# A change to a kernel

A Trainium2 kernel in raw Bass. Each change is traced through the code before it is run; then its result is given, and at the end why.

## The inputs

From the reference program:

~~~python
D_MODEL = 1024
BATCH = 1
SEQ = 512
DEPTH = 1
CHUNK = 64
MEM_LEN = 256
NORM_EPS = 1e-6
GN_EPS = 1e-5
LRU_W = 512
LRU_BLOCKS = 8
LRU_BW = LRU_W // LRU_BLOCKS
CONV_W = 4
LRU_C = 8.0
CA_HEADS = 8
CA_HD = 64
CA_PREV = 8
CA_BAND = (CA_PREV + 1) * CHUNK
REL_CLIP = 128
RET_HEADS = 8
RET_HD = 64
RET_VD = 64
DIFF_HEADS = 4
DIFF_HD = 64
DIFF_VD = 2 * DIFF_HD
Q_BLOCK = 128
MX_HEADS = 4
MX_HD = 128
N_GROUPS = 4
EXP_PER_GROUP = 8
N_EXPERTS = N_GROUPS * EXP_PER_GROUP
TOP_K = 2
D_EXPERT = 512
MOE_BLOCK = 256
N_BRANCH = 4
BRANCH_W = 512
SPLIT_WIDTHS = (
    LRU_W, LRU_W,
    CA_HEADS * CA_HD, CA_HEADS * CA_HD, CA_HEADS * CA_HD,
    RET_HEADS * RET_HD, RET_HEADS * RET_HD, RET_HEADS * RET_VD, RET_HEADS * RET_VD,
    DIFF_HEADS * 2 * DIFF_HD, DIFF_HEADS * 2 * DIFF_HD, DIFF_HEADS * DIFF_VD,
    N_BRANCH * D_MODEL,
)
IN_COLS = sum(SPLIT_WIDTHS)
kernel_name = "hybrid_lru_chunkattn_retention_diffattn_hmoe"
~~~

The reference program's inputs, by name, type and shape:

~~~text
x: float32 [1, 512, 1024]
mem: float32 [1, 256, 1024]
norm_mix: float32 [1, 1024]
w_in: float32 [1, 1024, 10240]
conv_w: float32 [1, 4, 512]
conv_b: float32 [1, 512]
lru_wa: float32 [1, 8, 64, 64]
lru_ba: float32 [1, 512]
lru_wx: float32 [1, 8, 64, 64]
lru_bx: float32 [1, 512]
lru_lambda: float32 [1, 512]
ca_rel_bias: float32 [1, 8, 257]
diff_lambda: float32 [1, 4, 64]
diff_subln: float32 [1, 128]
w_branch: float32 [1, 4, 512, 1024]
w_out: float32 [1, 1024, 1024]
norm_mem: float32 [1, 1024]
mem_norm: float32 [1024]
w_mq: float32 [1, 1024, 512]
w_mk: float32 [1, 1024, 512]
w_mv: float32 [1, 1024, 512]
w_mo: float32 [1, 512, 1024]
norm_ffn: float32 [1, 1024]
w_group: float32 [1, 1024, 4]
b_group: float32 [1, 4]
w_router: float32 [1, 1024, 32]
b_router: float32 [1, 32]
w1: float32 [1, 32, 1024, 512]
w3: float32 [1, 32, 1024, 512]
w2: float32 [1, 32, 512, 1024]
final_norm: float32 [1024]
~~~

## The kernel

This version passes the check below. Parts that the changes do not touch are left out, as marked.

~~~python
from contextlib import ExitStack
import numpy as np
import concourse.bass as bass
from concourse import mybir
F32 = mybir.dt.float32
F32R = mybir.dt.float32r
U32 = mybir.dt.uint32
I32 = mybir.dt.int32
ALU = mybir.AluOpType
ACT = mybir.ActivationFunctionType
AX_X = mybir.AxisListType.X
P = 128
D = 1024
N = 512
# ... lines 15 to 17 left out
T = N // P
BW = 512
KB = BW // P
HD = 64
HEADS = 8
# ... lines 23 to 26 left out
PER_GROUP = 8
# ... lines 28 to 32 left out
GN_EPS = 1e-5
# ... lines 34 to 36 left out
LOGITS = GROUPS + EXPERTS
# ... lines 38 to 46 left out
BQ0, BK0, CQ0, CK0, DQ0, DK0 = (KB * i for i in range(6))
# ... lines 48 to 56 left out
class Steps:
    def __init__(self, eng, sem):
        self.eng, self.sem, self.n = eng, sem, 0
    def after(self, ins):
        self.n += 1
        ins.then_inc(self.sem, 1)
        self.eng.wait_ge(self.sem, self.n)
def trunk(nc, a, out):
    stack = ExitStack()
    with stack:
        held = []
        def sem(name):
            held.append(nc.alloc_semaphore(name=name))
            return held[-1]
# ... lines 71 to 74 left out
        def sbuf(ctx, name, shape, dt=F32):
            return ctx.enter_context(nc.sbuf_tensor(name, shape, dt))
# ... lines 77 to 82 left out
        x_at = -(-nc.sbuf_base // 32) * 32
# ... lines 84 to 95 left out
        def rms_transposed(ctx, pfx, src, tiles, gain, dst, first=None, keep=None, gain_row=None):
            s_ss, s_ms, s_sq, s_rinv, s_xn = (sem(f"{pfx}_{n}") for n in ("ss", "ms", "sq", "rinv", "xn"))
            s_tp, s_ev = [sem(f"{pfx}_tp{i}") for i in range(2)], [sem(f"{pfx}_ev{i}") for i in range(2)]
            s_hi = sem(f"{pfx}_hi")
            with ExitStack() as c:
# ... lines 101 to 110 left out
                def _(act):
                    for st in range(tiles + 1):
# ... lines 113 to 119 left out
                        if st:
                            act.wait_ge(s_ms, st)
                            nc.scalar.activation(ss[:, st - 1:st], ss[:, st - 1:st], ACT.Sqrt).then_inc(s_sq, 1)
                    act.wait_ge(s_start, first.ready)
                    if isinstance(dst, tuple):
                        for k in range(KD):
                            act.wait_ge(s_tp[k % 2], k // 2 + 1)
                            nc.scalar.activation(dst[0][:, k, :], ps[k % 2][:, 0:tiles * P], ACT.Copy,
                                                 scale=gain[:, k:k + 1]).then_inc(s_hi, 1)
# ... lines 129 to 131 left out
                    for k in range(1, KD, 2):
                        act.wait_ge(s_tp[1], k // 2 + 1)
                        nc.scalar.activation(dst[:, k, :], ps[1][:, 0:tiles * P], ACT.Copy,
                                             scale=1.0 if gain is None else gain[:, k:k + 1]
                                             ).then_inc(s_ev[1], 1)
                @block.vector
                def _(dve):
                    if gain_row is not None:
                        dve.wait_ge(s_start, first.ready)
                    for st in range(tiles + 1):
# ... lines 142 to 145 left out
                        if st:
                            t = st - 1
                            dve.wait_ge(s_sq, st)
                            nc.vector.reciprocal(ss[:, t:st], ss[:, t:st]).then_inc(s_rinv, 1)
# ... lines 150 to 156 left out
                    if isinstance(dst, tuple):
                        for k in range(KD):
                            dve.wait_ge(s_hi, k + 1)
                            nc.vector.scalar_tensor_tensor(dst[1][:, k, :], ps[k % 2][:, 0:tiles * P],
                                                           gain[:, k:k + 1], dst[0][:, k, :].bitcast(F32),
                                                           ALU.mult, ALU.subtract).then_inc(s_ev[k % 2], 1)
# ... lines 163 to 188 left out
        zR = nc.alloc_sbuf_tensor_at("zR", [P, 6 * KB, N], F32R, offset=z_at)
        m_hi = nc.alloc_sbuf_tensor_at("m_hi", [P, KD, N], F32R, offset=z_at)
        v_at = -(-nc.sbuf_base // 32) * 32
        vtok = sbuf(mix, "vtok", [P, 3, T, BW])
        ax, ag = (nc.alloc_sbuf_tensor_at(n, [P, KB, N], F32, offset=v_at + KB * N * 4 * j)
                  for j, n in enumerate(("ax", "ag")))
        ya_hi, ya_lo = (nc.alloc_sbuf_tensor_at(n, [P, KB, N], F32R, offset=v_at + KB * N * 4 * j)
                        for j, n in enumerate(("ya_hi", "ya_lo")))
        sq = nc.alloc_sbuf_tensor_at("lru_sq", [P, KB, N], F32, offset=v_at + KB * N * 4 * 2)
        m_at = -(-nc.sbuf_base // 32) * 32
# ... lines 199 to 205 stand in the diff
        def piece_of(n):
            if n < MIX_PIECES:
                return a["w_mix"][n].rearrange("(p k) n -> p k n", k=KD), CHUNK_W
            if n < OUT0:
                return a["w_gb"][n - MIX_PIECES], UNIT
# ... lines 211 to 221 left out
        def hi_weights(act, n):
            w = piece_of(n)[1]
            act.wait_ge(w_seen[n % 2], 16 * (n // 2 + 1))
            nc.scalar.copy(w_hi[n % 2][:, 0:w], w_raw[n % 2][:, 0:w]).then_inc(w_himade, 1)
        def lo_weights(dve, n):
            w = piece_of(n)[1]
            dve.wait_ge(w_himade, n + 1)
            nc.vector.tensor_tensor(w_lo[n % 2][:, 0:w], w_raw[n % 2][:, 0:w], w_hi[n % 2][:, 0:w].bitcast(F32),
                                    ALU.subtract).then_inc(w_split, 1)
        with ExitStack() as c:
            p_b = [nc.alloc_sbuf_tensor_at(f"b_p{i}", [P, N], F32, offset=x_at + 2048 * i) for i in range(4)]
# ... lines 233 to 240 stand in the diff
            o_d = [nc.alloc_sbuf_tensor_at(f"d_o{i}", [P, T, P], F32, offset=m_at + 2048 * (5 + i)) for i in range(2)]
            sq_d = nc.alloc_sbuf_tensor_at("d_sq", [P, T, P], F32, offset=m_at + 2048 * 7)
            xc, tr = (nc.alloc_sbuf_tensor_at("lru_" + n, [P, KB, N], F32, offset=x_at + 8192 * j)
                      for j, n in enumerate(("xc", "tr")))
            ti = ax
            bias = [nc.alloc_sbuf_tensor_at(f"rel_bias{i}", [P, N], F32, offset=m_at + 2048 * i) for i in range(4)]
            decay = [nc.alloc_sbuf_tensor_at(f"decay{i}", [P, N], F32, offset=m_at + 2048 * (4 + i)) for i in range(4)]
            alibi = nc.alloc_sbuf_tensor_at("alibi", [P, DIFF_HEADS, N], F32, offset=m_at)
            xn = nc.alloc_sbuf_tensor_at("xn1", [P, T, D], F32, offset=m_at)
            junk = nc.alloc_sbuf_tensor_at("junk1", [P, D], F32, offset=top - T * BW * 4)
            memT = [nc.alloc_sbuf_tensor_at(f"memT{j}", [P, KD, MEM], F32R, offset=z_at + 2048 * (CQ0 + 4 * j))
                    for j in range(2)]
            junk_m = nc.alloc_sbuf_tensor_at("junk_m", [P, D], F32, offset=z_at + 2048 * DQ0)
            xn2 = nc.alloc_sbuf_tensor_at("xn2", [P, T, D], F32, offset=z_at + 2048 * DQ0)
            junk2 = nc.alloc_sbuf_tensor_at("junk2", [P, D], F32, offset=top - T * BW * 4)
            pT_m = [nc.alloc_sbuf_tensor_at(f"m_pT{h}", [P, MT, N], F32, offset=z_at + 2048 * DQ0 + 4096 * h)
                    for h in range(MX_HEADS)]
            kT = nc.alloc_sbuf_tensor_at("m_kT", [P, MX_HEADS, MEM], F32, offset=v_at + 16384)
            vm = nc.alloc_sbuf_tensor_at("m_v", [P, MT, BW], F32, offset=v_at + 16384 + 4096)
            qT = nc.alloc_sbuf_tensor_at("m_qT", [P, MX_HEADS, N], F32, offset=m_at)
            o_m = [nc.alloc_sbuf_tensor_at(f"m_oT{j}", [P, MX_HEADS, N], F32R, offset=(m_at + 8192, v_at)[j])
                   for j in range(2)]
            p_m = [nc.alloc_sbuf_tensor_at(f"m_p{i}", [P, MEM], F32, offset=v_at + 8192 + 1024 * i) for i in range(3)]
            tg = [sbuf(c, f"tg{b}", [P, N]) for b in range(2)]
            wa_sb, wx_sb = (sbuf(c, n, [P, KB, P]) for n in ("wa_sb", "wx_sb"))
# ... lines 266 to 272 stand in the diff
            sums, sums_m, sums2 = (sbuf(c, n, [P, T]) for n in ("sums", "sums_m", "sums2"))
            nmax_m, rsum_m = (sbuf(c, "m_" + n, [P, MX_HEADS * T]) for n in ("nmax", "rsum"))
            pz = [psum(c, f"pz{j}") for j in range(2)]
            pa = [psum(c, f"pa{j}") for j in range(6)]
            ps_s, ps_c, ps_y = pa[0:2], pa[0:4], pa[5]
            ps_tb, ps_ob = pa[2:4], pa[4]
            ps_t, ps_o = pa[2], pa[3:5]
            ps_r, ps_i = pa[0:2], pa[2:4]
            ps_w = [pa[0:4], [pz[0], pz[1], pa[4], pa[5]]]
            z_mm, z_act, z_dve = sem("z_mm"), sem("z_act"), sem("z_dve")
            g_gate, g_tanh, g_unit, g_mul, g_sum, g_hi, g_lo, o_mm, o_x, x_back, m_in = (
                sem("g_" + n) for n in ("gate", "tanh", "unit", "mul", "sum", "mhi", "mlo", "omm", "ox", "x", "mem"))
            b_in = [sem(f"b_in{i}") for i in range(4)]
# ... lines 286 to 293 stand in the diff
            l_w, l_xc, l_g, l_act, l_e, l_sp, l_in, l_th, l_ge, l_sq, l_y, l_hi, l_lo = (
                sem("l_" + n) for n in ("w", "xc", "g", "act", "e", "sp", "inner", "tanh", "ge", "sq", "y", "yhi",
                                        "ylo"))
            x1_ss, x1_ms, x1_sq, x1_ri, x1_xn, x1_tp, x1_hi, x1_lo = (
                sem("x1_" + n) for n in ("ss", "ms", "sq", "ri", "xn", "tp", "hi", "lo"))
            mm_ss, mm_ms, mm_sq, mm_xn, mm_tp, mm_hi, mm_lo = (
                sem("mm_" + n) for n in ("ss", "ms", "sq", "xn", "tp", "hi", "lo"))
            x2_ss, x2_ms, x2_sq, x2_xn, x2_tp, x2_hi, x2_lo = (
                sem("x2_" + n) for n in ("ss", "ms", "sq", "xn", "tp", "hi", "lo"))
            e_s, e_mx, e_exp, e_nrm, e_t, e_pT, e_o, e_ohi, e_olo, e_mm, e_x = (
                sem("m_" + n) for n in ("s", "mx", "exp", "nrm", "t", "pT", "o", "ohi", "olo", "mm", "x"))
            s_ident, s_small, s_rows = (sem("in_" + n) for n in ("ident", "small", "rows"))
            s_dve = sem("mix_dve")
            SC_M = float(P) ** -0.5
            U_M = MX_HEADS * T
            GELU_C, GELU_S = 0.044715, float(np.sqrt(2.0 / np.pi))
# ... lines 310 to 316 stand in the diff
            C_AT, D_AT, G_AT = 18, 4 * 9 + 18, 4 * 18
            FIRST_STEP = 6
            K0, K1, Q0, Q1, V0, V1 = range(6)
            block = c.enter_context(nc.Block())
# ... lines 321 to 331 left out
            def wait_over(eng, q, n):
                if n > 0:
                    eng.wait_ge(q, n)
            def z_out(n, j):
                g, b = divmod(n, 2)
# ... lines 337 to 342 stand in the diff
            def mem_out(c_, j):
                if c_ in (K0, K1):
                    return kT[:, 2 * (c_ - K0) + j, :], pz[j][:, 0:MEM]
                if c_ in (Q0, Q1):
                    return qT[:, 2 * (c_ - Q0) + j, :], pz[j][:]
                return vm[:, j, (c_ - V0) * CW:(c_ - V0 + 1) * CW], pz[j][:, 0:CW]
            def by_head(o):
                return o.rearrange("p (e t d) -> p t e d", e=2, t=T)
# ... lines 351 to 363 left out
            def _(pool):
                def load_bias(h):
                    pool.dma_start(bias[h % 4][:], a["rel_tiles"][h]).then_inc(b_in[h % 4], 16)
                def mask(h):
                    pool.wait_ge(b_in[h % 4], 16 * (h // 4 + 1))
# ... lines 369 to 374 stand in the diff
                for h in range(4):
                    load_decay(h)
                pool.dma_start(wa_sb[:], a["wa_bd"].rearrange("t c d -> c t d")).then_inc(l_w, 16)
                pool.dma_start(wx_sb[:], a["wx_bd"].rearrange("t c d -> c t d")).then_inc(l_w, 16)
                for h in range(4):
                    mask(h)
                for h in range(4, HEADS):
# ... lines 382 to 386 left out
                for h in range(4, HEADS):
                    pool.wait_ge(c_p, 2 * T * ((h - 4) // 2 + 1))
                    load_decay(h)
                pool.wait_ge(c_y, KB)
# ... lines 391 to 397 left out
            def _(pe):
# ... lines 399 to 401 left out
                def mix_beat(n, q):
                    b, j, half = n % 2, q // 2, q % 2
                    if half == 0:
                        if j == 0:
                            pe.wait_ge(w_split, n + 1)
                        wait_over(pe, (z_act, z_dve)[j], n)
                    if n // 2 in TOK:
                        at = (2 * j + half) * P
                        for k in range(KD):
                            wh, wl = (w[b][:, k * CW:(k + 1) * CW] for w in (w_hi, w_lo))
                            for m, (hp, wp) in enumerate(((hT_hi, wh), (hT_hi, wl), (hT_lo, wh))):
                                last = nc.tensor.matmul(pz[j][:, half * CW:(half + 1) * CW], hp[:, k, at:at + P], wp,
# ... lines 414 to 423 left out
                def unit_beat(u, q):
                    b = u % 2
                    if q == 0:
# ... lines 427 to 429 left out
                        else:
                            pe.wait_ge(z_act, MIX_PIECES)
# ... lines 432 to 443 left out
                    if u % KD == 0:
                        pe.wait_ge((b_lo, c_lo, d_lo, l_lo)[u // KD], KB)
                    y_hi, y_lo = Y_OF[u // KD]
                    for k in range(KB):
                        o = (KD + k) * P
                        hi, lo = w_hi[b][:, o:o + P], w_lo[b][:, o:o + P]
                        for m, (yp, wp) in enumerate(((y_hi, hi), (y_hi, lo), (y_lo, hi))):
                            last = nc.tensor.matmul(pz[1][:], wp, yp[:, k, :],
                                                    start=(k == 0 and m == 0), stop=(k == KB - 1 and m == 2))
                    last.then_inc(g_unit, 1)
                def y_turn(src, k):
                    for t in range(T):
                        last = nc.tensor.transpose(ps_y[:, t * P:(t + 1) * P], src[k % 2][:, t, :], ident[:])
                    return last
# ... lines 458 to 461 left out
                def step_b(s):
                    if s < U_B // 2:
                        k, t = divmod(s, T)
                        wait_over(pe, b_min, 2 * s)
                        for e in range(2):
                            lo = e * HD
                            nc.tensor.matmul(ps_s[e][:, 0:(t + 1) * P],
                                             zT[lo:lo + HD, BQ0 + k, t * P:(t + 1) * P],
                                             zT[lo:lo + HD, BK0 + k, 0:(t + 1) * P],
# ... lines 471 to 477 left out
                    if 0 <= s - 2 < U_B // 2:
                        u = s - 2
                        k, t = divmod(u, T)
                        if t == 0:
                            wait_over(pe, b_o, k)
                        for e in range(2):
                            pe.wait_ge(b_pT, 2 * u + e + 1)
                            o = (e * T + t) * HD
                            for b in range(t + 1):
                                last = nc.tensor.matmul(ps_ob[:, o:o + HD], pT_b[e][:, b * P:(b + 1) * P],
                                                        vtok[:, BV, b, (2 * k + e) * HD:(2 * k + e + 1) * HD],
                                                        start=(b == 0), stop=(b == t))
                            last.then_inc(b_pv, 1)
                    k, r = divmod(s - 6, T)
                    if r == 0 and 0 <= k < KB:
                        pe.wait_ge(b_o, k + 1)
# ... lines 494 to 506 stand in the diff
                            pe.wait_ge(b_pT, U_B)
                        for j in (2 * r, 2 * r + 1):
                            wait_over(pe, c_p, 2 * (k * T + j) - 2)
                            for e in range(2):
                                lo = e * HD
                                nc.tensor.matmul(ps_c[2 * (j % 2) + e][:, 0:N - j * P],
                                                 zT[lo:lo + HD, CK0 + k, j * P:(j + 1) * P],
                                                 zT[lo:lo + HD, CQ0 + k, j * P:N],
                                                 start=True, stop=True).then_inc(c_s, 1)
                    k, r = divmod(s - 2, 2)
# ... lines 517 to 533 stand in the diff
                        h, t = divmod(s, T)
                        if s == 0:
                            pe.wait_ge(c_p, HEADS * T)
                        for m in range(2):
                            wait_over(pe, d_min, 2 * (s - 1) + m + 1)
                            nc.tensor.matmul(ps_s[m][:, 0:(t + 1) * P],
                                             zT[m * HD:(m + 1) * HD, DQ0 + h, t * P:(t + 1) * P],
                                             zT[m * HD:(m + 1) * HD, DK0 + h, 0:(t + 1) * P],
# ... lines 542 to 546 left out
                        p_turn(ps_t, p_d[u % 3][0], u % T + 1).then_inc(d_t, 1)
                    if 0 <= s - 3 < U_D:
                        u = s - 3
                        h, t = divmod(u, T)
                        pe.wait_ge(d_pT, u + 1)
# ... lines 552 to 558 stand in the diff
                            last = nc.tensor.matmul(ps_o[h % 2][:, t * P:(t + 1) * P], pT_d[u % 2][:, b * P:(b + 1) * P],
                                                    vtok[:, DV, b, h * P:(h + 1) * P], start=(b == 0), stop=(b == t))
                        last.then_inc(d_pv, 1)
                    h, r = divmod(s - 9, 4)
                    if r == 0 and 0 <= h < DIFF_HEADS:
# ... lines 564 to 566 left out
                        else:
                            pe.wait_ge(c_lo, KB)
                        y_turn(o_d, h).then_inc(d_tp, 1)
# ... lines 570 to 587 left out
                def mem_beat(c_, q):
                    b, j, half, z = c_ % 2, q // 2, q % 2, MIX_PIECES + c_
                    if half == 0:
                        if j == 0:
                            pe.wait_ge(w_split, MEM0 + c_ + 1)
                        if c_ == K0:
                            pe.wait_ge(o_x, T + j + 1)
                        else:
                            pe.wait_ge((z_act, z_dve)[j], z)
                    for k in range(half * 4, half * 4 + 4):
                        if c_ == Q0 and j == 0:
# ... lines 599 to 628 left out
                def values(h):
                    pe.wait_ge(e_pT, MT * (h + 1))
                    if h < 2:
                        pe.wait_ge((z_act, z_dve)[h], MIX_PIECES + V1 + 1)
# ... lines 633 to 704 left out
                for g in range(2 * T):
                    t, half = divmod(g, 2)
                    wait_over(pe, e_x, g - 3)
                    for k in range(KB):
# ... lines 709 to 712 left out
                        at = k % 2 * D + half * BW
                        wh, wl = (w[k // 2][:, at:at + BW] for w in (w_hi, w_lo))
# ... lines 715 to 719 left out
            def _(act):
# ... lines 721 to 725 left out
                def empty(n):
                    act.wait_ge(z_mm, 2 * n + 1)
                    dst, src = z_out(n, 0)
                    if n < 2:
                        nc.scalar.activation(dst, src, ACT.Copy, scale=SC).then_inc(z_act, 1)
                    else:
                        nc.scalar.copy(dst, src).then_inc(z_act, 1)
                def y_hi(s_tp, s_hi, at, k):
                    act.wait_ge(s_tp, k + 1)
                    nc.scalar.copy(zR[:, at + k, :], ps_y[:]).then_inc(s_hi, 1)
                def step_b(s):
                    if s < U_B // 2:
                        k, t = divmod(s, T)
                        w = (t + 1) * P
                        for e in range(2):
                            p, at = p_b[2 * (s % 2) + e][:, 0:w], (2 * k + e) * T + t
                            act.wait_ge(b_min, 2 * s + e + 1)
                            nc.scalar.activation(p, p, ACT.Exp, scale=-1.0, bias=nmax_b[:, at:at + 1],
                                                 accum_out=rsum_b[:, at:at + 1]).then_inc(b_exp, 1)
                    k, r = divmod(s - 6, T)
                    if r == 0 and 0 <= k < KB:
                        y_hi(b_tp, b_hi, BQ0, k)
                def step_c(s):
                    k, r = divmod(s, 2)
                    if r == 0 and 0 <= k < KB:
# ... lines 751 to 765 stand in the diff
                        for m in range(2):
                            act.wait_ge(d_min, 2 * s + m + 1)
                            nc.scalar.activation(p_d[s % 3][m][:, 0:w], p_d[s % 3][m][:, 0:w], ACT.Exp, scale=-1.0,
                                                 bias=nmax_d[:, m, s:s + 1],
                                                 accum_out=rsum_d[:, m, s:s + 1]).then_inc(d_exp, 1)
                    h, r = divmod(s - 7, 4)
                    if r == 0 and 0 <= h < DIFF_HEADS:
                        m = ms[:, h * T:(h + 1) * T]
                        act.wait_ge(d_v, h + 1)
                        nc.scalar.activation(m, m, ACT.Sqrt).then_inc(d_sq, 1)
                    h, r = divmod(s - 9, 4)
                    if r == 0 and 0 <= h < DIFF_HEADS:
                        y_hi(d_tp, d_hi, DQ0, h)
                def decay_terms():
                    nc.scalar.activation(sp_lam[:, 0, :], lru_lam, ACT.Abs).then_inc(l_e, 1)
                    act.wait_ge(l_e, 1)
                    nc.scalar.activation(sp_lam[:, 1, :], sp_lam[:, 0, :], ACT.Exp, scale=-1.0).then_inc(l_e, 1)
                    act.wait_ge(d_lam, 1)
                    nc.scalar.activation(lam[:, 0:2], lam[:, 0:2], ACT.Exp).then_inc(d_le, 1)
                def gelu_tanh(t):
                    act.wait_ge(l_in, t + 1)
                    nc.scalar.activation(tr[:, t, :], tr[:, t, :], ACT.Tanh, scale=GELU_S).then_inc(l_th, 1)
                def gates_tanh(t):
# ... lines 789 to 792 left out
                    nc.scalar.activation(tr[:, t, :], ps_r[t % 2][:], ACT.Tanh, scale=0.5,
                                         bias=sp_lam[:, 2, t:t + 1]).then_inc(l_act, 1)
                    nc.scalar.activation(ti[:, t, :], ps_i[t % 2][:], ACT.Tanh, scale=0.5,
                                         bias=sp_lam[:, 3, t:t + 1]).then_inc(l_act, 1)
                    act.wait_ge(l_act, 3 * t + 2)
                    nc.scalar.activation(tr[:, t, :], tr[:, t, :], ACT.Tanh, scale=sp_lam[:, 0, t:t + 1],
                                         bias=sp_lam[:, 0, t:t + 1]).then_inc(l_act, 1)
                def roots():
                    act.wait_ge(l_act, 3 * KB)
                    for t in range(KB):
                        nc.scalar.activation(sq[:, t, :], tr[:, t, :], ACT.Sqrt).then_inc(l_sq, 1)
                def lru_hi(t):
                    act.wait_ge(l_y, t + 1)
                    nc.scalar.copy(ya_hi[:, t, :], tr[:, t, :]).then_inc(l_hi, 1)
                def merged_hi(i):
                    act.wait_ge(g_sum, 2 * KD + i + 1)
                    nc.scalar.copy(m_hi[:, i, :], macc[:, i, :]).then_inc(g_hi, 1)
                def tanh(u):
# ... lines 811 to 815 left out
                    nc.scalar.activation(tg[u % 2][:], pz[0][:], ACT.Tanh, scale=0.5).then_inc(g_tanh, 1)
                def squares(st, src, dst, scratch, s_ss):
# ... lines 818 to 821 left out
                def root(t, dst, s_ms, s_sq):
                    act.wait_ge(s_ms, t + 1)
                    nc.scalar.activation(dst[:, t:t + 1], dst[:, t:t + 1], ACT.Sqrt).then_inc(s_sq, 1)
# ... lines 825 to 829 left out
                def mem_empty(c_):
                    act.wait_ge(z_mm, 2 * (MIX_PIECES + c_) + 1)
                    dst, src = mem_out(c_, 0)
                    nc.scalar.copy(dst, src).then_inc(z_act, 1)
                def step_m(s):
                    act.wait_ge(e_mx, s + 1)
                    wait_over(act, e_t, s - 2)
                    nc.scalar.activation(p_m[s % 3][:], ps_s[s % 2][:, 0:MEM], ACT.Exp, scale=SC_M,
                                         bias=nmax_m[:, s:s + 1], accum_out=rsum_m[:, s:s + 1]).then_inc(e_exp, 1)
                def values_hi(h):
                    act.wait_ge(e_o, h + 1)
                    nc.scalar.copy(o_m[0][:, h, :], pz[h % 2][:]).then_inc(e_ohi, 1)
# ... lines 842 to 929 left out
            def _(dve):
# ... lines 931 to 941 left out
                def y_lo(s_hi, s_lo, at, k):
                    dve.wait_ge(s_hi, k + 1)
                    nc.vector.tensor_tensor(zR[:, at + KB + k, :], ps_y[:], zR[:, at + k, :].bitcast(F32),
                                            ALU.subtract).then_inc(s_lo, 1)
                def step_b(s):
                    if s < U_B // 2:
                        k, t = divmod(s, T)
# ... lines 949 to 951 left out
                        for e in range(2):
# ... lines 953 to 955 left out
                            nc.vector.tensor_tensor_reduce(p_b[2 * (s % 2) + e][:, 0:w], ps_s[e][:, 0:w],
                                                           bias[h % 4][:, N - w:N], -1.0, 3e38, ALU.add, ALU.min,
# ... lines 958 to 965 left out
                    k, r = divmod(s - 5, T)
                    if r == 0 and 0 <= k < KB:
                        rs = rsum_b[:, 2 * T * k:2 * T * (k + 1)]
                        dve.wait_ge(b_pv, 2 * T * (k + 1))
                        do.after(nc.vector.reciprocal(rs, rs))
                        wait_over(dve, b_tp, k - 1)
                        nc.vector.tensor_tensor(o_b[k % 2][:].rearrange("p t (e d) -> p t e d", e=2), by_head(ps_ob[:]),
                                                rs.rearrange("p (e t) -> p t e", e=2).unsqueeze(3).to_broadcast(
                                                    [P, T, 2, HD]), ALU.mult).then_inc(b_o, 1)
# ... lines 975 to 1007 stand in the diff
                            for h in (2 * k, 2 * k + 1):
                                dve.wait_ge(c_in[h % 4], 16 * (h // 4 + 1))
                            wait_over(dve, c_pv, k)
                        for j in (2 * r, 2 * r + 1):
                            for e in range(2):
                                dve.wait_ge(c_s, 2 * (k * T + j) + e + 1)
                                nc.vector.tensor_tensor(pd[e][:, C_OFF[j]:C_OFF[j] + N - j * P],
                                                        ps_c[2 * (j % 2) + e][:, 0:N - j * P],
                                                        decay[(2 * k + e) % 4][:, 0:N - j * P], ALU.mult
                                                        ).then_inc(c_p, 1)
                    k, r = divmod(s - 1, 2)
                    if r == 0 and 0 <= k < KB:
                        silu(k)
# ... lines 1021 to 1033 stand in the diff
                    do.after(nc.vector.tensor_tensor(sq_d[:], o, o, ALU.mult))
                    do.after(nc.vector.tensor_reduce(m, sq_d[:], AX_X, ALU.add))
                    nc.vector.tensor_scalar(m, m, 1.0 / P, GN_EPS, ALU.mult, ALU.add).then_inc(d_v, 1)
                def finish_d(h):
                    o, m = o_d[h % 2][:], ms[:, h * T:(h + 1) * T]
                    wide = [P, T, P]
                    dve.wait_ge(d_sq, h + 1)
                    do.after(nc.vector.reciprocal(m, m))
                    do.after(nc.vector.tensor_scalar(m, m, 1.0 - LAM_INIT, None, ALU.mult))
                    do.after(nc.vector.tensor_tensor(o, o, m.unsqueeze(2).to_broadcast(wide), ALU.mult))
                    nc.vector.tensor_tensor(o, o, subln.unsqueeze(1).to_broadcast(wide), ALU.mult).then_inc(d_y, 1)
                def step_d(s):
                    if 0 <= s < U_D:
                        h, t = divmod(s, T)
# ... lines 1048 to 1056 left out
                    if 0 <= s - 1 < U_D:
# ... lines 1058 to 1060 left out
                        do.after(nc.vector.reciprocal(coef[:, u:u + 1], rsum_d[:, 1, u:u + 1]))
# ... lines 1062 to 1072 left out
                    h, r = divmod(s - 6, T)
                    if r == 0 and 0 <= h < DIFF_HEADS:
                        rs = rsum_d[:, 0, h * T:(h + 1) * T]
                        dve.wait_ge(d_pv, h * T + T)
                        do.after(nc.vector.reciprocal(rs, rs))
                        wait_over(dve, d_tp, h - 1)
                        nc.vector.tensor_tensor(o_d[h % 2][:], ps_o[h % 2][:].rearrange("p (t e) -> p t e", t=T),
                                                rs.unsqueeze(2).to_broadcast([P, T, P]), ALU.mult).then_inc(d_o, 1)
# ... lines 1081 to 1117 left out
                def convolve(t):
                    if t == 0:
                        dve.wait_ge(z_act, MIX_PIECES)
# ... lines 1121 to 1182 left out
                def normed(t, src, out_, dst, s_sq, s_xn):
                    dve.wait_ge(s_sq, t + 1)
                    do.after(nc.vector.reciprocal(dst[:, t:t + 1], dst[:, t:t + 1]))
                    nc.vector.tensor_scalar(out_[:, t, :], src[:, t, :], dst[:, t:t + 1], None, ALU.mult
                                            ).then_inc(s_xn, 1)
                def turned_lo(ks, dst, hi, gain, w, s_hi, s_lo):
                    for k in ks:
                        dve.wait_ge(s_hi, k + 1)
                        nc.vector.scalar_tensor_tensor(dst[:, k, :], pa[k % 6][:, 0:w], gain[:, k:k + 1],
                                                       hi[:, k, :].bitcast(F32), ALU.mult, ALU.subtract
                                                       ).then_inc(s_lo, 1)
                def mem_empty(c_):
                    dve.wait_ge(z_mm, 2 * (MIX_PIECES + c_) + 2)
                    dst, src = mem_out(c_, 1)
                    nc.vector.tensor_copy(dst, src).then_inc(z_dve, 1)
                def step_m(s):
                    if s < U_M:
                        dve.wait_ge(e_s, s + 1)
                        do.after(nc.vector.reduce_max(nmax_m[:, s:s + 1], ps_s[s % 2][:, 0:MEM], AX_X))
                        nc.vector.tensor_scalar(nmax_m[:, s:s + 1], nmax_m[:, s:s + 1], -SC_M, None, ALU.mult
                                                ).then_inc(e_mx, 1)
                    if 0 <= s - 1 < U_M:
                        u = s - 1
                        dve.wait_ge(e_exp, u + 1)
                        do.after(nc.vector.reciprocal(rsum_m[:, u:u + 1], rsum_m[:, u:u + 1]))
# ... lines 1208 to 1214 left out
                def values_lo(h):
                    dve.wait_ge(e_ohi, h + 1)
                    nc.vector.tensor_tensor(o_m[1][:, h, :], pz[h % 2][:], o_m[0][:, h, :].bitcast(F32), ALU.subtract
# ... lines 1218 to 1224 left out
                dve.wait_ge(s_small, 16)
                turned_lo(range(KD), hT_lo, hT_hi, gain_mix, N, x1_hi, x1_lo)
                dve.wait_ge(s_rows, 16)
                lambdas()
                for n in range(MIX_PIECES):
# ... lines 1230 to 1235 stand in the diff
                        if q == 3:
                            empty(n)
                        if n >= FIRST_STEP:
                            i = at_chunk(n, q)
                            if q % 2:
# ... lines 1241 to 1326 left out
        s_raw = [sem(f"e_raw{j}") for j in range(DEEP * PIECES)]
        s_used = [sem(f"e_used{j}") for j in range(DEEP * PIECES)]
        s_scattered = sem("scattered")
        s_xw = sem("xn_stored")
# ... lines 1331 to 1355 left out
        with ExitStack() as c:
# ... lines 1357 to 1360 left out
            s_w, s_c = sem("r_w"), sem("r_const")
# ... lines 1362 to 1380 left out
            top = sbuf(c, "top", [P, 2, T, PER_GROUP])
# ... lines 1382 to 1397 left out
            s_lrow, s_lcopy = sem("r_lrow"), sem("r_lcopy")
            s_l, s_dve, s_gm, s_ex, s_d01, s_e2, s_hot, s_pc, s_at, s_dest, s_fl, s_fw, s_it = (
                sem("r_" + n) for n in ("l", "dve", "gmax", "gexp", "d01", "e2", "hot", "pc",
# ... lines 1401 to 1442 left out
            def _(act):
                act.dma_start(xn_dram.rearrange("(t p) d -> p t d", p=P), xn[:]).then_inc(s_xw, 16)
                act.wait_ge(s_lrow, 1)
                nc.scalar.copy(lrow[:], ps_r[0:LOGITS, :]).then_inc(s_lcopy, 1)
                act.wait_ge(s_gm, 1)
                for t in range(T):
                    nc.scalar.activation(junk[:, 0, t, 0:GROUPS], lg[:, t, 0:GROUPS], ACT.Exp,
                                         bias=sm[:, 0, t:t + 1], accum_out=sm[:, 1, t:t + 1]).then_inc(s_ex, 1)
# ... lines 1451 to 1454 left out
            def _(dve):
# ... lines 1456 to 1462 left out
                bias = router_bias.unsqueeze(1).to_broadcast([P, T, LOGITS])
# ... lines 1464 to 1469 left out
                nc.vector.tensor_scalar(sm[:, 0, :], top[:, 0, :, 0], -1.0, None, ALU.mult).then_inc(s_gm, 1)
# ... lines 1471 to 1524 left out
        with ExitStack() as c:
# ... lines 1526 to 1536 left out
            ps_u, ps_y = ([psum(c, f"e_{n}{b}") for b in range(2)] for n in "uy")
            ys_halves = ys_dram.rearrange("s (h d) -> (s h) d", h=2)
            s_xs, s_ys = ([sem(f"e_{n}{b}") for b in range(2)] for n in ("xs", "ys"))
            s_tx, s_xT, s_tn, s_h3, s_hm, s_hd, s_ht, s_hT, s_yo = (
                sem("e_" + n) for n in ("tx", "xT", "tanh", "h3", "hm", "hd", "ht", "hT", "yo"))
            s_lst, s_ids, s_jobs, s_jobs_out, s_dve = (sem("e_" + n) for n in ("list", "ids", "jobs", "jobs_out", "dve"))
            o_xs, o_ys, o_tx, o_xT, o_up, o_tn, o_h3, o_id, o_hm, o_hd, o_ht, o_hT, o_dn, o_yo, o_xo = (
                sem("o_" + n) for n in ("xs", "ys", "tx", "xT", "up", "tanh", "h3", "id", "hm", "hd", "ht", "hT",
                                        "down", "yo", "xo"))
            o_raw = [sem(f"o_raw{n}") for n in range(PIECES)]
            last_x, last_y = nc.gpsimd.alloc_register("last_x"), nc.gpsimd.alloc_register("last_y")
            s_turn, o_zero = sem("o_turn"), sem("o_zero")
# ... lines 1549 to 1554 left out
            f_ld = [[sem(f"f_ld{ch}{t}") for t in range(T)] for ch in range(2)]
            f_x, f_ss, f_ms, f_sq, f_o, f_done, f_gain = (
                sem("f_" + n) for n in ("x", "ss", "ms", "sq", "o", "done", "gain"))
# ... lines 1558 to 1780 left out
            def _(act):
                def rows_in(q):
                    act.wait_ge(s_tx, q + 1)
                    consumed(act, q - 2, W3B)
                    nc.scalar.copy(xT[q % 2][:], ps_x[:]).then_inc(s_xT, 1)
                def hidden_in(q):
                    act.wait_ge(s_ht, q + 1)
                    consumed(act, q - 2, W2B)
                    nc.scalar.copy(hT[q % 2][:], ps_h[:]).then_inc(s_hT, 1)
                def halves(q):
                    consumed(act, q, W1B)
                    wait(act, s_hd, q)
                    nc.scalar.activation(tn[:], ps_u[q % 2][0:FIRST, :], ACT.Tanh, scale=0.5).then_inc(s_tn, 1)
                    consumed(act, q, W3B)
                    nc.scalar.copy(h3[:], ps_u[q % 2][FIRST:P, :]).then_inc(s_h3, 1)
                def y_copy(q):
                    consumed(act, q, W2B)
                    wait(act, s_ys[q % 2], 16 * (q // 2))
                    nc.scalar.copy(yo[q % 2][:], ps_y[q % 2][:]).then_inc(s_yo, 1)
# ... lines 1800 to 1814 left out
                with act.If(n > 0):
                    with act.Fori(0, n) as r:
                        act.wait_ge(o_tx, r + 1)
                        nc.scalar.copy(xT[0][:], ps_x[:]).then_inc(o_xT, 1)
                        act.wait_ge(o_up, r + 1)
                        nc.scalar.activation(tn[:], ps_u[0][0:FIRST, :], ACT.Tanh, scale=0.5).then_inc(o_tn, 1)
                        nc.scalar.copy(h3[:], ps_u[0][FIRST:P, :]).then_inc(o_h3, 1)
                        act.wait_ge(o_ht, r + 1)
                        nc.scalar.copy(hT[0][:], ps_h[:]).then_inc(o_hT, 1)
                        act.wait_ge(o_dn, r + 1)
                        nc.scalar.copy(yoo[:], ps_y[0][:]).then_inc(o_yo, 1)
# ... lines 1826 to 1828 left out
                for t in range(T):
                    act.wait_ge(f_x, t + 1)
                    nc.scalar.activation(junk, x_sb[:, t, :], ACT.Square, accum_out=ss[:, t:t + 1]).then_inc(f_ss, 1)
                    act.wait_ge(f_ms, t + 1)
                    nc.scalar.activation(ss[:, t:t + 1], ss[:, t:t + 1], ACT.Sqrt).then_inc(f_sq, 1)
            @block.vector
            def _(dve):
# ... lines 1836 to 1884 left out
                def scale(t):
# ... lines 1886 to 1938 left out
def laid_out(i):
    w_in = i["w_in"][0]
    at = [512 * n for n in range(13)]
    ax, ag, bq, bk, bv, cq, ck, cv, cg, dq, dk, dv = (w_in[:, at[n]:at[n + 1]] for n in range(12))
# ... lines 1943 to 1985 left out
~~~

## The check

Each version is built for the chip and then run in the instruction-level simulator with its race detector on. The run must end, and the outputs must be finite and agree with the reference within bounds. A version can fail by a data race, a semaphore race, a deadlock, NaN or inf, wrong values, a read of memory that it has not written, or a refusal by the build. The simulator fills memory that was never written with NaN and refuses most reads of bytes that still belong to an earlier tile.

## Change 1, to the kernel above

~~~diff
--- before.py
+++ after.py
@@ -199,7 +199,7 @@
         macc = sbuf(mix, "macc", [P, KD, N])
         m_lo = nc.alloc_sbuf_tensor_at("m_lo", [P, KD, N], F32R, offset=m_at)
         top = nc.sbuf_usable_end // 32 * 32
-        cg = nc.alloc_sbuf_tensor_at("cg", [P, T, BW], F32, offset=top - T * BW * 4)
+        cg = nc.alloc_sbuf_tensor_at("cg", [P, KB, N], F32, offset=top - T * BW * 4)
         mem_sb = nc.alloc_sbuf_tensor_at("mem_sb", [P, MEM // P, D], F32, offset=top - T * BW * 4)
         w_seen, w_himade, w_split = [sem(f"s_raw{b}") for b in range(2)], sem("s_hi"), sem("s_split")
         s_x_in = [sem(f"x_in{t}") for t in range(T)]
@@ -233,8 +233,8 @@
             pT_b = [nc.alloc_sbuf_tensor_at(f"b_pT{i}", [P, N], F32, offset=x_at + 2048 * (4 + i)) for i in range(2)]
             o_b = [nc.alloc_sbuf_tensor_at(f"b_o{i}", [P, T, P], F32, offset=x_at + 2048 * (6 + i)) for i in range(2)]
             pd = [nc.alloc_sbuf_tensor_at(f"c_p{i}", [P, 10 * P], F32, offset=x_at + 5120 * i) for i in range(2)]
-            o_c = [nc.alloc_sbuf_tensor_at(f"c_o{i}", [P, T, P], F32, offset=x_at + 2048 * (5 + i)) for i in range(2)]
-            sq_c = nc.alloc_sbuf_tensor_at("c_sq", [P, 2 * T, HD], F32, offset=x_at + 2048 * 7)
+            y_c = [nc.alloc_sbuf_tensor_at(f"c_y{i}", [P, N], F32, offset=x_at + 2048 * (5 + i)) for i in range(2)]
+            sq_c = nc.alloc_sbuf_tensor_at("c_sq", [P, N], F32, offset=x_at + 2048 * 7)
             p_d = [[nc.alloc_sbuf_tensor_at(f"d_p{i}{m}", [P, N], F32, offset=x_at + 2048 * (2 * i + m))
                     for m in range(2)] for i in range(3)]
             pT_d = [nc.alloc_sbuf_tensor_at(f"d_pT{i}", [P, N], F32, offset=x_at + 2048 * (7 - i)) for i in range(2)]
@@ -266,7 +266,8 @@
             sp_lam = sbuf(c, "sp_lam", [P, 4, KB])
             U_B, U_C, U_D = HEADS * T, KB, DIFF_HEADS * T
             nmax_b, rsum_b = (sbuf(c, "b_" + n, [P, U_B]) for n in ("nmax", "rsum"))
-            mu, var = (sbuf(c, "c_" + n, [P, KB, 2 * T]) for n in ("mu", "var"))
+            mu = sbuf(c, "c_mu", [P, T * HEADS])
+            over_head, gn_eps = sbuf(c, "c_over", [P, P]), sbuf(c, "c_eps", [P, 1])
             nmax_d, rsum_d = (sbuf(c, "d_" + n, [P, 2, U_D]) for n in ("nmax", "rsum"))
             coef, ms = (sbuf(c, "d_" + n, [P, U_D]) for n in ("coef", "ms"))
             lam, lamt = sbuf(c, "d_lam", [P, 4]), sbuf(c, "d_lamt", [P, HD])
@@ -286,8 +287,9 @@
             b_mask, b_s, b_min, b_exp, b_t, b_pT, b_pv, b_o, b_tp, b_hi, b_lo = (
                 sem("b_" + n) for n in ("mask", "s", "min", "exp", "t", "pT", "pv", "o", "tp", "yhi", "ylo"))
             c_in = [sem(f"c_in{i}") for i in range(4)]
-            c_s, c_p, c_pv, c_o, c_v, c_sq, c_th, c_y, c_tp, c_hi, c_lo = (
-                sem("c_" + n) for n in ("s", "p", "pv", "o", "var", "sqrt", "tanh", "y", "tp", "yhi", "ylo"))
+            c_s, c_p, c_pv, c_q, c_v, c_sq, c_th, c_y, c_hi, c_lo, c_mid, c_ones = (
+                sem("c_" + n) for n in ("s", "p", "pv", "squares", "var", "sqrt", "tanh", "y", "yhi", "ylo", "mid",
+                                        "ones"))
             d_in, d_s, d_min, d_exp, d_at, d_t, d_pT, d_pv, d_o, d_v, d_sq, d_y, d_tp, d_hi, d_lo, d_lam, d_le = (
                 sem("d_" + n) for n in ("in", "s", "min", "exp", "at", "t", "pT", "pv", "o", "var", "sqrt", "y", "tp",
                                         "yhi", "ylo", "lam", "lexp"))
@@ -310,7 +312,7 @@
             SC = float(HD) ** -0.5
             C_OFF = [0, 4 * P, 7 * P, 9 * P]
             Z_OF = [BQ0, BK0, None, CQ0, CK0, None, None, DQ0, DK0, None, None, None]
-            TOK = {2: vtok[:, 0, :, :], 5: vtok[:, 1, :, :], 6: cg[:], 9: vtok[:, 2, :, :]}
+            TOK = {2: vtok[:, 0, :, :], 5: vtok[:, 1, :, :], 9: vtok[:, 2, :, :]}
             Y_OF = ((zR[:, BQ0:BQ0 + KB, :], zR[:, BK0:BK0 + KB, :]), (zR[:, CQ0:CQ0 + KB, :], zR[:, CK0:CK0 + KB, :]),
                     (zR[:, DQ0:DQ0 + KB, :], zR[:, DK0:DK0 + KB, :]), (ya_hi[:], ya_lo[:]))
             BV, CV, DV = 0, 1, 2
@@ -337,6 +339,8 @@
                 if g in TOK:
                     return (TOK[g][:, 2 * j:2 * j + 2, b * CW:(b + 1) * CW],
                             pz[j][:].rearrange("p (t n) -> p t n", t=2))
+                if g == 6:
+                    return cg[:, 2 * b + j, :], pz[j][:]
                 if g < 10:
                     return zT[:, Z_OF[g] + 2 * b + j, :], pz[j][:]
                 return (ax, ag)[g - 10][:, 2 * b + j, :], pz[j][:]
@@ -369,6 +373,12 @@
                     nc.gpsimd.memset(bias[h % 4][0:CHUNK, N - CHUNK:N], MASKED).then_inc(b_mask, 1)
                 def load_decay(h):
                     pool.dma_start(decay[h % 4][:], a["decay"][:, h, :]).then_inc(c_in[h % 4], 16)
+                nc.gpsimd.memset(over_head[:], 0.0).then_inc(c_ones, 1)
+                for e in range(2):
+                    pool.wait_ge(c_ones, e + 1)
+                    nc.gpsimd.memset(over_head[e * HD:(e + 1) * HD, e * HD:(e + 1) * HD], 1.0 / HD).then_inc(c_ones, 1)
+                pool.wait_ge(c_ones, 3)
+                nc.gpsimd.memset(gn_eps[:], GN_EPS).then_inc(c_ones, 1)
                 pool.wait_ge(x1_tp, KD)
                 for h in range(4):
                     load_bias(h)
@@ -494,13 +504,15 @@
                         wait_over(pe, b_lo, k)
                         y_turn(o_b, k).then_inc(b_tp, 1)
                 def step_c(s):
-                    k, r = divmod(s - 4, 2)
+                    k, r = divmod(s - 3, 2)
                     if r == 0 and 0 <= k < KB:
-                        pe.wait_ge(c_y, k + 1)
-                        wait_over(pe, c_lo, k)
+                        pe.wait_ge(c_q, k + 1)
                         if k == 0:
+                            pe.wait_ge(c_ones, 4)
                             pe.wait_ge(b_lo, KB)
-                        y_turn(o_c, k).then_inc(c_tp, 1)
+                        else:
+                            pe.wait_ge(c_sq, k)
+                        nc.tensor.matmul(ps_y[:], over_head[:], sq_c[:], start=True, stop=True).then_inc(c_v, 1)
                     k, r = divmod(s, 2)
                     if 0 <= k < U_C:
                         if s == 0:
@@ -517,17 +529,16 @@
                     if r == 0 and 0 <= k < U_C:
                         pe.wait_ge(c_p, 2 * T * (k + 1))
                         if k:
-                            pe.wait_ge(c_o, k)
+                            pe.wait_ge(c_y, k)
                         else:
+                            pe.wait_ge(c_mid, 1)
                             pe.wait_ge(b_o, KB)
-                        for e in range(2):
-                            for i in range(T):
-                                o = (e * T + i) * HD
-                                for j in range(i + 1):
-                                    p = C_OFF[j] + (i - j) * P
-                                    last = nc.tensor.matmul(ps_ob[:, o:o + HD], pd[e][:, p:p + P],
-                                                            vtok[:, CV, j, (2 * k + e) * HD:(2 * k + e + 1) * HD],
-                                                            start=(j == 0), stop=(j == i))
+                        for j in range(T):
+                            for e in range(2):
+                                p = C_OFF[j]
+                                last = nc.tensor.matmul(ps_ob[e * HD:(e + 1) * HD, j * P:N],
+                                                        vtok[:, CV, j, (2 * k + e) * HD:(2 * k + e + 1) * HD],
+                                                        pd[e][:, p:p + N - j * P], start=(j == 0), stop=(j == T - 1))
                         last.then_inc(c_pv, 1)
                 def step_d(s):
                     if 0 <= s < U_D:
@@ -552,7 +563,7 @@
                         if u == 0:
                             pe.wait_ge(z_dve, MIX_PIECES - 4)
                             pe.wait_ge(z_act, MIX_PIECES - 4)
-                            pe.wait_ge(c_o, KB)
+                            pe.wait_ge(c_y, KB)
                         if t == 0:
                             wait_over(pe, d_o, h - 1)
                         for b in range(t + 1):
@@ -751,15 +762,20 @@
                         if k == 0:
                             act.wait_ge(z_dve, MIX_PIECES - 10)
                         wait_over(act, c_y, k - 1)
-                        nc.scalar.activation(tg[k % 2][:].rearrange("p (t e) -> p t e", t=T),
-                                             cg[:, :, k * P:(k + 1) * P], ACT.Tanh, scale=0.5).then_inc(c_th, 1)
+                        nc.scalar.activation(tg[k % 2][:], cg[:, k, :], ACT.Tanh, scale=0.5).then_inc(c_th, 1)
                     k, r = divmod(s - 4, 2)
                     if r == 0 and 0 <= k < KB:
-                        y_hi(c_tp, c_hi, CQ0, k)
+                        act.wait_ge(c_y, k + 1)
+                        nc.scalar.copy(zR[:, CQ0 + k, :], y_c[k % 2][:]).then_inc(c_hi, 1)
+                    k, r = divmod(s - 2, 2)
+                    if r == 0 and 0 <= k < KB:
+                        act.wait_ge(c_pv, k + 1)
+                        wait_over(act, c_y, k)
+                        nc.scalar.activation(sq_c[:], ps_ob[:], ACT.Square).then_inc(c_q, 1)
                     k, r = divmod(s - 3, 2)
                     if r == 0 and 0 <= k < KB:
                         act.wait_ge(c_v, k + 1)
-                        nc.scalar.activation(var[:, k, :], var[:, k, :], ACT.Sqrt).then_inc(c_sq, 1)
+                        nc.scalar.activation(sq_c[:], ps_y[:], ACT.Sqrt, bias=gn_eps[:]).then_inc(c_sq, 1)
                 def step_d(s):
                     if 0 <= s < U_D:
                         w = (s % T + 1) * P
@@ -975,33 +991,33 @@
                     k, r = divmod(s - 7, T)
                     if r == 0 and 0 <= k < KB:
                         y_lo(b_hi, b_lo, BQ0, k)
-                def centre(k):
-                    o = o_c[k % 2][:].rearrange("p t (e d) -> p (t e) d", e=2)
-                    m, v, wide = mu[:, k, :], var[:, k, :], [P, 2 * T, HD]
-                    dve.wait_ge(c_o, k + 1)
-                    do.after(nc.vector.tensor_reduce(m, o, AX_X, ALU.add))
-                    do.after(nc.vector.tensor_scalar(m, m, 1.0 / HD, None, ALU.mult))
-                    do.after(nc.vector.tensor_tensor(o, o, m.unsqueeze(2).to_broadcast(wide), ALU.subtract))
-                    do.after(nc.vector.tensor_tensor(sq_c[:], o, o, ALU.mult))
-                    do.after(nc.vector.tensor_reduce(v, sq_c[:], AX_X, ALU.add))
-                    nc.vector.tensor_scalar(v, v, 1.0 / HD, GN_EPS, ALU.mult, ALU.add).then_inc(c_v, 1)
+                def centre_values():
+                    dve.wait_ge(z_act, 12)
+                    v = vtok[:, CV, :, :].rearrange("p t (h d) -> p (t h) d", h=HEADS)
+                    do.after(nc.vector.tensor_reduce(mu[:], v, AX_X, ALU.add))
+                    do.after(nc.vector.tensor_scalar(mu[:], mu[:], 1.0 / HD, None, ALU.mult))
+                    nc.vector.tensor_tensor(v, v, mu[:].unsqueeze(2).to_broadcast([P, T * HEADS, HD]), ALU.subtract
+                                            ).then_inc(c_mid, 1)
                 def silu(k):
-                    g = tg[k % 2][:].rearrange("p (t e) -> p t e", t=T)
+                    g = tg[k % 2][:]
                     if k == 0:
                         dve.wait_ge(z_act, MIX_PIECES - 10)
                     dve.wait_ge(c_th, k + 1)
-                    do.after(nc.vector.scalar_tensor_tensor(g, g, 1.0, cg[:, :, k * P:(k + 1) * P], ALU.add, ALU.mult))
+                    do.after(nc.vector.scalar_tensor_tensor(g, g, 1.0, cg[:, k, :], ALU.add, ALU.mult))
                 def finish_c(k):
-                    o = o_c[k % 2][:].rearrange("p t (e d) -> p (t e) d", e=2)
-                    g, v = tg[k % 2][:].rearrange("p (u d) -> p u d", d=HD), var[:, k, :]
                     dve.wait_ge(c_sq, k + 1)
-                    do.after(nc.vector.reciprocal(v, v))
-                    do.after(nc.vector.tensor_tensor(o, o, v.unsqueeze(2).to_broadcast([P, 2 * T, HD]), ALU.mult))
-                    nc.vector.scalar_tensor_tensor(o, o, 0.5, g, ALU.mult, ALU.mult).then_inc(c_y, 1)
+                    do.after(nc.vector.reciprocal(sq_c[:], sq_c[:]))
+                    do.after(nc.vector.tensor_tensor(sq_c[:], sq_c[:], tg[k % 2][:], ALU.mult))
+                    wait_over(dve, c_hi, k - 1)
+                    wait_over(dve, c_lo, k - 1)
+                    nc.vector.scalar_tensor_tensor(y_c[k % 2][:], ps_ob[:], 0.5, sq_c[:], ALU.mult, ALU.mult
+                                                   ).then_inc(c_y, 1)
                 def step_c(s):
                     k, r = divmod(s - 5, 2)
                     if r == 0 and 0 <= k < KB:
-                        y_lo(c_hi, c_lo, CQ0, k)
+                        dve.wait_ge(c_hi, k + 1)
+                        nc.vector.tensor_tensor(zR[:, CK0 + k, :], y_c[k % 2][:], zR[:, CQ0 + k, :].bitcast(F32),
+                                                ALU.subtract).then_inc(c_lo, 1)
                     k, r = divmod(s, 2)
                     if 0 <= k < U_C:
                         if r == 0:
@@ -1021,13 +1037,6 @@
                     k, r = divmod(s - 3, 2)
                     if r == 0 and 0 <= k < KB:
                         finish_c(k)
-                    k, r = divmod(s - 2, 2)
-                    if r == 0 and 0 <= k < U_C:
-                        dve.wait_ge(c_pv, k + 1)
-                        wait_over(dve, c_tp, k - 1)
-                        nc.vector.tensor_copy(o_c[k % 2][:].rearrange("p t (e d) -> p t e d", e=2), by_head(ps_ob[:])
-                                              ).then_inc(c_o, 1)
-                        centre(k)
                 def squares(h):
                     o, m = o_d[h % 2][:], ms[:, h * T:(h + 1) * T]
                     dve.wait_ge(d_o, h + 1)
@@ -1230,6 +1239,8 @@
                     if n == 2:
                         lambda_sum()
                         softplus()
+                    if n == 13:
+                        centre_values()
                     for q in range(4):
                         if q == 1:
                             lo_part(n + 1)
~~~

### Trace

1. Hunks in order.
 - `cg` becomes `[P, KB, N]`, same bytes.
 - `o_c` becomes `y_c` (x_at slots 5 and 6 of 2048 bytes); `sq_c` stays in slot 7 with a new shape.
 - `mu` is reshaped, `var` dropped, `over_head` and `gn_eps` added.
 - `c_o`, `c_tp` go; `c_q`, `c_mid`, `c_ones` come.
 - `TOK` loses group 6; `z_out` gets a group 6 case.
 - Pool memsets `over_head`, `gn_eps`.
 - PE `step_c`: `y_turn` becomes an `over_head` matmul into `ps_y` at s-3; PV is written transposed into `ps_ob`.
 - PE `step_d` waits `c_y` instead of `c_o`.
 - Act: new tanh shape, copy of `y_c` to zR, Square, Sqrt with bias.
 - DVE: `centre_values`, `finish_c`, the low-part subtraction; copy and `centre` removed; call at n == 13.

2. `cg`: 4·512·4 = 8192 bytes, as before. Group 6 now goes to `cg[:, 2 * b + j, :]`, one 128-feature chunk per `pz[j]`, the form used for zT. With 6 out of `TOK`, `if n // 2 in TOK` sends PE to the other branch, whose lines are left out but already serve zT groups. Readers `cg[:, k, :]` match. Closed.

3. Pool: memset of all of `over_head`, then two 64×64 blocks at 1/64, each behind a `c_ones` wait, then `gn_eps`; the count ends at 4. PE waits `c_ones` 4 before the first matmul on it. Act's Sqrt waits `c_v`, which follows that wait, so `gn_eps` is written too. Partition starts 0 and 64 are multiples of 32.

4. Are the centred values complete when read? CV is group 5, pieces 10 and 11. `dve.wait_ge(z_act, 12)` covers act's half. DVE's own half of piece 11 has no direct wait, and the Trainium skill's VectorE page says the drain does not make a same-engine read safe. But DVE's `empty(12)` needs PE's second half of piece 12 by the form of act's `empty`, and PE's `wait_over(pe, (z_act, z_dve)[j], n)` with n = 12 needs `z_dve` 12 first. Closed. The two `mu` operations go through `do.after`; `c_mid` gates PV at k = 0. Removing the mean of v over 64 features removes the mean of the linear output, so Square alone gives the variance.

5. PV: out is `ps_ob[e*64:(e+1)*64, j*P:N]`, stationary `[128, 64]`, moving `[128, N - j*P]`. j = 0 starts over all 512 columns; j = 1, 2, 3 add over 384, 256, 128. Do the two `start` flags clear each other? By the PSUM page the cleared region is the bank in the written quadrants; e = 0 takes quadrants 0 and 1, e = 1 takes 2 and 3. Closed. `pd` offsets 0, 4P, 7P, 9P match widths 4P, 3P, 2P, P.

6. Wait chain for k = 0: `c_pv` 1, Square, `c_q` 1, matmul, `c_v` 1, Sqrt, `c_sq` 1, `finish_c`, `c_y` 1. For k = 1, PV waits `c_y` 1, Square waits `c_y` 1, the matmul waits `c_sq` 1. `finish_c(3)` waits `c_hi` 2 and `c_lo` 2, produced at act s = 6 and DVE s = 7, ahead of DVE s = 9. No cycle. `ps_y` is handed from act's Sqrt to the next matmul by `c_sq`; for k = 0, `b_lo` KB frees it. D's first `y_turn` waits `c_lo` KB.

7. First use of x_at slots by C. `sq_c` slot 7 was `o_b[1]`: its last reader is `y_turn(o_b, 3)` on PE, at `step_b` 18. PV k = 0 follows on PE, and TensorE matmuls complete in program order by the skill, so `c_pv` 1 covers it. `y_c[0]` (slot 5, earlier `pT_b[1]`) is written after `c_sq`, also later. Closed.

8. Last use, against D. `pd` occupies slots 0 to 4; `p_d[0]` takes slots 0 and 1. DVE no longer takes `c_pv` 4 at s = 8. D's score matmul follows PV k = 3 on PE in the inferred order, so its completion covers the `pd` reads. Closed, given DVE's minimum waits on those scores.

9. `y_c[1]` is at `2048 * (5 + 1)`, slot 6. `pT_d` is at `2048 * (7 - i)`, so `pT_d[1]` is also slot 6. When is unit u = 1's pT written, compared with the last reads of `y_c[1]` (k = 3)? The old `o_c[1]` was read last by PE's `y_turn`, at s = 10; that read was on PE, ahead of later transposes there. Now the readers are act's `nc.scalar.copy(zR[:, CQ0 + k, :], y_c[k % 2][:])` at s = 10 and DVE's subtraction at s = 11. Formerly the subtraction read `ps_y`, not this buffer.

10. Schedule: `at_chunk` and the dispatch lines are left out, but the constants fit one reading. `G_AT` = 72 = 4·(24 - 6) counts chunks from piece 6; `D_AT` = 54 = 4·9 + 18 is a chunk; `C_AT` = 18 is in chunk pairs, i.e. chunk 36. Then C step s falls in chunks 36 + 2s and 37 + 2s, and D step s in chunk 54 + s. C step 9 is chunk 54/55, step 10 is 56/57, step 11 is 58/59. The shown `if q % 2:` suggests the odd one.

11. D side: PE does PV at `u = s - 3` behind `d_pT`. Act's `step_d` contains no pT copy, so DVE makes it (lines left out), at s - 2 or at latest s - 3. For u = 1 that is D step 3 or 4, chunk 57 or 58. DVE's subtraction for k = 3 is at chunk 59, later in its own queue. So slot 6 already holds D's transposed probabilities when `y_c[1]` is subtracted.

12. Does any wait hold that pT write behind act's copy (`c_hi` 4)? The write depends on `d_t` 2, which depends on `d_exp` for units 0 and 1, from act's D step 1 (chunk 55). Act's copy is in C step 10 (chunk 57), after those. PE's `pe.wait_ge(c_y, KB)` at u = 0 shows only that `y_c` was written, not read. No printed D line waits on `c_hi`, and the D lines ask `c_lo` KB only at D step 9. Act's read and DVE's write of slot 6 are therefore unordered.

13. The other two overlaps. `p_d[2][1]` on slot 5 is written in D step 2 (chunk 56), after DVE's subtraction for k = 2 in C step 9, which waited `c_hi` 3, with the `do.after` waits of `finish_c(3)` between: closed. `pT_d[0]` on slot 7 follows `finish_c(3)` on DVE, with DVE's `do.after` wait of D step 1 between them: closed.

14. Weighing: arithmetic, PSUM groups and waits inside C hold. The fault is slot 6: the lifetime of `y_c[1]` grew to act s = 10 and DVE s = 11, while `pT_d[1]` reuses it with no order against act's copy. The race comes first; on a chip wrong low parts of the last chunk would follow. The reservation is the unseen dispatch and pT lines. The forecast is a data race.

Verdict before the run: it fails with a data race (chance of passing: 30 in 100).

### Result

The version failed with a data race.

~~~text
RaceCondition: Single-core race (core 0)
WRITE(d_pT1_79) without proper synchronization with prior op READ(c_y1_70) which is Activation instruction #120, but this WRITE is only synchronized with Activation instructions through #118.
Prior Instruction I-4840 : ACT TensorCopy wait:S[c_y]>=4 out=[dt.float32r@zR_49_set+5632:[[12288, 128], [1, 512]]] in=[dt.float32@c_y1_70_set:[[512, 128], [1, 512]]]  update:S[c_yhi]++1
Current Instruction I-5902 : DVE TensorCopy wait:S[d_t]>=2 out=[dt.float32@d_pT1_79_set:[[512, 128], [1, 256]]] in=[dt.float32@pa2_set:[[512, 128], [1, 256]]]  update:S[d_pT]++1
  Fi
~~~

## Trying a fix

Steps 9 and 12 found it. I-4840 is act's copy behind `c_y` 4, reading `c_y1`; I-5902 is DVE's `d_pT1` write behind `d_t` 2, on the same slot. The write knows Activation only through #118, not #120. The message is cut after that.

~~~diff
--- before.py
+++ after.py
@@ -234,5 +234,6 @@
             o_b = [nc.alloc_sbuf_tensor_at(f"b_o{i}", [P, T, P], F32, offset=x_at + 2048 * (6 + i)) for i in range(2)]
             pd = [nc.alloc_sbuf_tensor_at(f"c_p{i}", [P, 10 * P], F32, offset=x_at + 5120 * i) for i in range(2)]
-            y_c = [nc.alloc_sbuf_tensor_at(f"c_y{i}", [P, N], F32, offset=x_at + 2048 * (5 + i)) for i in range(2)]
+            y_c = [nc.alloc_sbuf_tensor_at(f"c_y{i}", [P, N], F32, offset=(x_at + 2048 * 5, m_at + 2048 * 4)[i])
+                   for i in range(2)]
             sq_c = nc.alloc_sbuf_tensor_at("c_sq", [P, N], F32, offset=x_at + 2048 * 7)
             p_d = [[nc.alloc_sbuf_tensor_at(f"d_p{i}{m}", [P, N], F32, offset=x_at + 2048 * (2 * i + m))
~~~

`y_c[1]` moves to the bytes of `decay[0]`. Their last readers, head 4's products, precede `finish_c(1)` on DVE, and k = 3 uses only `decay[2]` and `decay[3]`. `alibi`, `o_d` and `sq_d` avoid that slot, so both late reads keep their data. No count or allocated space changes. The risk is `macc`, whose left-out writes likely follow DVE's subtraction, or a fault that the race hid. A pass is likely. Chance of passing: 85 in 100.

The patched version passed the check.

The pass confirms that moving `y_c[1]` off slot 6 cures the fault in the simulator (not run on a chip). It adds no wait and keeps the whole change. The price is a new sharing with `decay[0]` and `macc`; `xn1`, `m_lo` and `o_m[0]` also cover these bytes, which the forecast did not weigh. The first rests on the order of DVE's printed lines and the `do.after` waits in `finish_c`; for the second the forecast guessed at left-out `macc` writes, and the check reported nothing there. No second place with this slip shows in the printed lines.

## Why change 1 failed

The rule is that when two tensors share bytes, every read of the first must be ordered before the write of the second, as by a wait, a chain of waits across engines or an explicit drain. `pe.wait_ge(c_y, KB)` shows only that `y_c` was produced, not read, and no printed D line waits on `c_hi`.

Before the change PE's `y_turn` was the last reader of that slot and ACT read `ps_y`. PE's later transposes likely gave the order.

The overlap comes from the code. The skill's overview calls the engines unsynchronised, so a chip could store overwritten bytes too (not run).

The trace in hindsight. The right cause was reached, and steps 9 and 12 decided it.

The result settles that DVE writes `pT_d`, which step 11 inferred. Steps 10 and 11 placed chunks on a reading of left-out dispatch lines; neither the message nor the pass confirms those numbers. Step 11's second fault, the k = 3 subtraction reading slot 6 after D's write, is not named by the message. The patched version cannot have it, because `y_c[1]` no longer lies in slot 6, so its pass does not show whether the failing version had it.

To carry over. When a change moves a buffer's last reads to another engine or a later step, list every tensor whose bytes overlap it and find what orders the next writer of those bytes after the new last read, such as a wait, a chain of waits or an explicit drain; a semaphore raised by the buffer's producer does not do this.
